# A change to a kernel

A Trainium2 kernel in Tile for eight cores. Each change is traced through the code before it is run; then its result is given, and at the end why.

## The inputs

From the reference program:

~~~python
D_MODEL = 1024
BATCH = 1
SEQ = 512
DEPTH = 2
HEAD_DIM = 64
N_HEADS = D_MODEL // HEAD_DIM
MOBA_HEADS = N_HEADS // 4
DIL_HEADS = N_HEADS - MOBA_HEADS
SB_HEAD_DIM = 128
SB_HEADS = D_MODEL // SB_HEAD_DIM
MOBA_BLOCK = 256
MOBA_TOPK = 3
DILATED_PAIRS = ((128, 1), (512, 4), (2048, 16))
Q_BLOCK = 128
SB_GROUP_BLOCKS = 8
SB_CUM = 64
FFN_DIM = ((8 * D_MODEL // 3 + 127) // 128) * 128
CONV_WIDTH = 3
ROPE_THETA = 10000.0
LN_EPS = 1e-5
N_EVEN = (DEPTH + 1) // 2
N_ODD = DEPTH // 2
DEEPNORM_ALPHA = (2 * DEPTH) ** 0.25
DEEPNORM_BETA = (8 * DEPTH) ** -0.25
kernel_name = "hybrid_moba_dilated_stickbreak_convffn"
_drawn_inputs = setup_float32
def setup_float32(seed: int = 0) -> dict:
    key = jax.random.key(0)
    ks = jax.random.split(key, 20)
    D, F = D_MODEL, FFN_DIM
    sd = D ** -0.5
    def qkv_weight(k0, n):
        a, b, c = jax.random.split(k0, 3)
        wq = jax.random.normal(a, (n, D, D), jnp.float32) * sd
        wk = jax.random.normal(b, (n, D, D), jnp.float32) * sd
        wv = jax.random.normal(c, (n, D, D), jnp.float32) * sd * DEEPNORM_BETA
        return jnp.concatenate([wq, wk, wv], axis=-1)
    return {
        "x": jax.random.normal(ks[0], (BATCH, SEQ, D), jnp.float32),
        "w_qkv_ab": qkv_weight(ks[1], N_EVEN),
        "w_o_ab": jax.random.normal(ks[2], (N_EVEN, D, D), jnp.float32) * sd * DEEPNORM_BETA,
        "w_qkv_c": qkv_weight(ks[3], N_ODD),
        "w_o_c": jax.random.normal(ks[4], (N_ODD, D, D), jnp.float32) * sd * DEEPNORM_BETA,
        "ln_mix_g": 1.0 + 0.02 * jax.random.normal(ks[5], (DEPTH, D), jnp.float32),
        "ln_mix_b": 0.02 * jax.random.normal(ks[6], (DEPTH, D), jnp.float32),
        "w_up": jax.random.normal(ks[7], (DEPTH, D, 2 * F), jnp.float32) * sd * DEEPNORM_BETA,
        "conv_w": jax.random.normal(ks[8], (DEPTH, CONV_WIDTH, 2 * F), jnp.float32) * CONV_WIDTH ** -0.5,
        "conv_b": 0.01 * jax.random.normal(ks[9], (DEPTH, 2 * F), jnp.float32),
        "w_down": jax.random.normal(ks[10], (DEPTH, F, D), jnp.float32) * F ** -0.5 * DEEPNORM_BETA,
        "ln_ffn_g": 1.0 + 0.02 * jax.random.normal(ks[11], (DEPTH, D), jnp.float32),
        "ln_ffn_b": 0.02 * jax.random.normal(ks[12], (DEPTH, D), jnp.float32),
    }
def setup_float32(seed=0):
    import zlib
    import numpy as np
    out = dict(_drawn_inputs(seed))
    spreads = {}
    factors = {'conv_b': 29.443}
    for name, (base, spread) in spreads.items():
        noise = np.random.default_rng([zlib.crc32(name.encode()), seed]).standard_normal(out[name].shape)
        drawn = base * np.exp(spread * noise) if base else spread * noise
        out[name] = __import__('jax').numpy.asarray(drawn.astype(out[name].dtype))
    for name, factor in factors.items():
        out[name] = (out[name] * factor).astype(out[name].dtype)
    return out
def setup_inputs():
    return {k: jnp.asarray(v).astype(jnp.bfloat16) for k, v in setup_float32(0).items()}
~~~

## The kernel

This version passes the check below. Parts that the changes do not touch are left out, as marked.

~~~python
import numpy as np
import ml_dtypes
from concourse import mybir, bass
import concourse.tile as tile
BF = mybir.dt.bfloat16
F32 = mybir.dt.float32
ACT = mybir.ActivationFunctionType
ALU = mybir.AluOpType
AX = mybir.AxisListType
G8 = [list(range(8))]
S, D, F = 512, 1024, 2816
FS = F // 8
ALPHA = float((2 * 2) ** 0.25)
EPS = 1e-5
NEG = -1.0e30
def input_shard_spec():
    return {}
def _tables():
    bf = ml_dtypes.bfloat16
    ident = np.eye(128, dtype=np.float32)
    rot = np.zeros((128, 128), np.float32)
    for h in range(2):
# ... lines 23 to 42 left out
    c = np.tile(np.cos(ang), (4, 1)).astype(np.float32)
    s = np.tile(np.sin(ang), (4, 1)).astype(np.float32)
    rope = np.stack([c, s], 1)
    return cst, masks, rope
def kernel(tc, ins, outs):
# ... lines 48 to 55 left out
    NOSYNC = mybir.DependencyInfo(mybir.DependencyClass.NoSync, mybir.DependencyReason.DATA)
    SYNC = mybir.DependencyInfo(mybir.DependencyClass.Sync, mybir.DependencyReason.DATA)
    with contextlib.ExitStack() as es:
        cp = es.enter_context(tc.sbuf_pool(name="const", bufs=1))
        wp = es.enter_context(tc.sbuf_pool(name="weights", bufs=1))
        ap = es.enter_context(tc.sbuf_pool(name="acts", bufs=1))
        w2p = es.enter_context(tc.sbuf_pool(name="work", bufs=2))
        w3p = es.enter_context(tc.sbuf_pool(name="work3", bufs=3))
        psu = [es.enter_context(tc.psum_pool(name=f"psu{h}", bufs=3)) for h in range(2)]
        pso = [es.enter_context(tc.psum_pool(name=f"pso{h}", bufs=1)) for h in range(2)]
        def psum_u(name, h, shape=(128, 512), dt=F32):
            return psu[h].tile(list(shape), dt, name=name, tag=f"u{h}")
        cst = cp.tile([128, 6, 128], BF, name="cst")
        xall = ap.tile([128, 2, 8 * 512], BF, name="xall", tag="xall")
        xn = xall[:, 0, :].rearrange("p (t d) -> p t d", t=4)
        xo = ap.tile([64, D], BF, name="xo")
        mask = cp.tile([128, 2, 512], BF, name="mask")
        rope = cp.tile([128, 2, 512], F32, name="rope")
# ... lines 74 to 76 left out
        pid = nc.sync.partition_id()
        wqkv, wo, wup, wdn = [None] * 2, [None] * 2, [None] * 2, [None] * 2
        def dma(after=None, **kw):
            d = nc.sync.dma_start(**kw)
            if after is not None:
                tc.add_manual_dep(d.ins, after.ins.name, SYNC, reason="load gate")
            return d
        def load_wqkv(l, after=None):
            src = ins["w_qkv_ab"] if l == 0 else ins["w_qkv_c"]
            w = wp.tile([128, 8, 3, 128], BF, name=f"wqkv{l}")
            for j in range(3):
                dma(after, out=w[:, :, j, :],
                    in_=src[0, :, bass.ds(pid * 128 + j * D, 128)].rearrange("(c p) n -> p c n", p=128))
            wqkv[l] = w
        def load_wo(l, after=None):
            src = ins["w_o_ab"] if l == 0 else ins["w_o_c"]
            w = wp.tile([128, 8, D], BF, name=f"wo{l}", tag=f"wo{l}")
            for h in range(4):
                dma(after, out=w[:, 2 * h:2 * h + 2, :],
                    in_=src[0, 256 * h:256 * h + 256, :].rearrange("(c p) n -> p c n", p=128))
            wo[l] = w
        def load_wup(l, j, after=None):
            if j == 0:
                wup[l] = wp.tile([128, 8, 2, FS], BF, name=f"wup{l}")
            dma(after, out=wup[l][:, :, j, :],
                in_=ins["w_up"][l, :, bass.ds(pid * FS + j * F, FS)].rearrange("(c p) n -> p c n", p=128))
        def load_wdn(l, after=None):
            w = wp.tile([128, 3, D], BF, name=f"wdn{l}")
            dma(after, out=w[:, 0:2, :], in_=ins["w_down"][l, bass.ds(pid * FS, 256), :].rearrange("(j p) d -> p j d", p=128))
            dma(after, out=w[0:96, 2, :], in_=ins["w_down"][l, bass.ds(pid * FS + 256, 96), :])
            wdn[l] = w
        pid_s = nc.gpsimd.partition_id()
        gbrow = cp.tile([2, D], BF, name="gbrow")
        nc.gpsimd.dma_start(out=gbrow[0:1, :], in_=ins["ln_ffn_g"][1:2, :])
        nc.gpsimd.dma_start(out=gbrow[1:2, :], in_=ins["ln_ffn_b"][1:2, :])
        prow = cp.tile([8, D], BF, name="prow")
        for i, n in enumerate(["ln_mix_g", "ln_mix_b", "ln_ffn_g", "ln_ffn_b"]):
            nc.gpsimd.dma_start(out=prow[2 * i:2 * i + 2, :], in_=ins[n][:, :])
        crow = cp.tile([16, FS], BF, name="crow")
        for j in range(2):
            nc.gpsimd.dma_start(out=crow[6 * j:6 * j + 6, :],
                in_=ins["conv_w"][:, :, bass.ds(pid_s * FS + j * F, FS)].rearrange("l j f -> (l j) f"))
            nc.gpsimd.dma_start(out=crow[12 + 2 * j:14 + 2 * j, :], in_=ins["conv_b"][:, bass.ds(pid_s * FS + j * F, FS)])
        load_wqkv(0)
        dma(out=rope[:], in_=rope_d[:, :, :])
        dma(out=mask[:], in_=mask_d[bass.ds(pid, 1), :, :, :].rearrange("o p a b -> (o p) a b"))
        for h in range(2):
            dma(out=xo[32 * h:32 * h + 32, :], in_=x_in[0, bass.ds(pid * 32 + 256 * h, 32), :])
        load_wo(0)
        load_wup(0, 0)
        load_wup(0, 1)
        dma(out=cst[:, 2:6, :], in_=cst_d[:, 2:6, :])
        ident = cst[:, 0, :]
        rot = cst[:, 1, :]
        tri = cst[:, 2, :]
        mones = cst[:, 3, :]
        strict = cst[:, 4, :]
        mean_w = cst[:, 5, :]
        one_t = cp.tile([128, 1], F32, name="one_t")
        lna_t = cp.tile([128, 1], F32, name="lna_t")
        nc.vector.memset(lna_t[:], float(np.log(ALPHA)))
        nc.vector.memset(one_t[:], 1.0)
        warm = cp.tile([128, 512], BF, name="warm")
        nc.vector.memset(warm[:], 0.0)
        vpad = ap.tile([128, 4, 4, 64], BF, name="vpad")
        nc.gpsimd.memset(vpad[:], 0.0)
        qpad = ap.tile([128, 2, 512], BF, name="qpad")
        nc.gpsimd.memset(qpad[:], 0.0)
        def warmup(n, name):
            ps = psum_u(f"warm_{name}", 0)
            for _ in range(n):
                nc.tensor.matmul(ps[:], lhsT=warm[:, 0:128], rhs=warm[:], start=True, stop=True)
        tab = {"pre": None, "name": None, "used": []}
        def table(name):
            if tab["name"] == name:
                return
            pre = nc.scalar.preload_act_table_set(name)
            for u in tab["used"]:
                tc.add_manual_dep(pre.ins, u.name, NOSYNC, reason="act table")
            tab.update(pre=pre, name=name, used=[])
        def act(o, i, func, **kw):
            table("silu_and_others" if func == ACT.Silu else "natural_log_exp_and_others")
            a_ = nc.scalar.activation(o, i, func, **kw)
            tc.add_manual_dep(a_.ins, tab["pre"].ins.name, NOSYNC, reason="act table")
            tab["used"].append(a_.ins)
            return a_
# ... lines 163 to 165 left out
        for c in range(8):
            pt = psum_u(f"xt{c}", c % 2, dt=BF)
            for t in range(4):
                nc.tensor.transpose(pt[:, t * 128:(t + 1) * 128], xn[:, t, c * 128:(c + 1) * 128], ident)
            if c % 2 == 0:
                nc.vector.tensor_copy(xT[:, c, :], pt[:])
            else:
                nc.scalar.copy(xT[:, c, :], pt[:])
        par = cp.tile([128, 8, 8], F32, name="par")
        cpm = cp.tile([128, 3, 16], F32, name="cpm")
        parb = cp.tile([128, 8, 8], BF, name="parb")
        gb = cp.tile([128, 8, 8, 32], BF, name="gb")
        ab = {i: cp.tile([128, 8, 32], F32, name=f"ab{i}") for i in (2, 3, 6)}
        ub = [ap.tile([128, 2, 514], BF, name=f"ub{c}") for c in range(3)]
        for c in range(3):
            nc.gpsimd.memset(ub[c][:, :, 0:2], 0.0)
        res0 = [ap.tile([128, 8, 32], F32, name=f"res0{h}") for h in range(2)]
        def setup_params():
            pt = psum_u("xo_t", 0, dt=BF)
            for c in range(8):
                nc.tensor.transpose(pt[:, c * 64:(c + 1) * 64], xo[:, c * 128:(c + 1) * 128], cst[0:64, 0, 0:64])
# ... lines 187 to 192 left out
            for c in range(3):
                n = 128 if c < 2 else 96
                nc.tensor.transpose(pp[0:n, 64 + c * 16:80 + c * 16], crow[:, c * 128:c * 128 + n], cst[0:16, 0, 0:16])
            nc.vector.tensor_copy(par[:].rearrange("p a b -> p (a b)"), pp[:, 0:64])
# ... lines 197 to 199 left out
            for i in range(8):
                nc.gpsimd.tensor_copy(gb[:, i, :, :], par[:, :, i:i + 1].broadcast_to([128, 8, 32]))
        def alpha_rows(i):
            nc.gpsimd.tensor_scalar(ab[i][:], par[:, :, i:i + 1].broadcast_to([128, 8, 32]), ALPHA, None, op0=ALU.mult)
        dgt = {}
        def conv_diags(l):
            c, n = 2, 96
            for j in range(2):
                for i in range(3):
                    d = cp.tile([128, 128], BF, name=f"dt{l}{j}{i}")
                    nc.vector.tensor_scalar(d[0:n, 0:n], ident[0:n, 0:n], cpm[0:n, c, 6 * j + 3 * l + i:6 * j + 3 * l + i + 1],
                                            None, op0=ALU.mult)
                    dgt[l, c, j, i] = d
        wrows = {}
        def weight_rows(name, w, gi, tiles):
            width = tiles[-1][1] + tiles[-1][2]
            t = cp.tile([2, width], BF, name=f"wr_{name}")
# ... lines 217 to 223 left out
            cols = w2p.tile([128, 16], BF, name=f"wcs_{name}", tag="wcs")
# ... lines 225 to 238 left out
        UPT = [((j, slice(c * 128, min(c * 128 + 128, FS))), j * FS + c * 128, 128 if c < 2 else 96)
               for j in range(2) for c in range(3)]
        QKT = [((j,), j * 128, 128) for j in range(3)]
        def exchange(dst, src, st, **pat):
            with tc.collective(replica_groups=G8, shared_outs=[dst], sems=1, stream=st) as cc:
                (r,) = cc.sems
                inc = cc.remote_dma_broadcast_einops(dst, src, remote_sem=r, **pat)
                cc.wait_inc(r, inc, acquire=[dst])
                return cc.last_trigger
        def a2a(dst, src, st):
            return exchange(dst, src, st, rearrange="R p S f -> S p R f")
        def allgather(dst, src, st):
            return exchange(dst, src, st, repeat="R p f -> S p R f")
        STR = ["sa", "sb"]
        STT = ["ta", "tb"]
        def stats(tag, yb, m_ps):
            sq = w2p.tile([128, 256], BF, name=f"sq_{tag}", tag="ln_sq")
# ... lines 256 to 261 left out
            nm = w2p.tile([128, 32], F32, name=f"nm_{tag}", tag="ln_nm")
            v = w2p.tile([128, 32], F32, name=f"v_{tag}", tag="ln_v")
            nc.vector.tensor_scalar(nm[:], st[:, 0:32], -1.0, None, op0=ALU.mult)
            nc.scalar.activation(v[:], st[:, 0:32], ACT.Square)
            nc.vector.tensor_tensor(v[:], st[:, 32:64], v[:], op=ALU.subtract)
            nc.vector.tensor_scalar(v[:], v[:], 0.0, EPS, op0=ALU.max, op1=ALU.add)
            act(v[:], v[:], ACT.Ln)
            return nm, v
        def norm_send(tag, h, m_ps, rx, gi, bi, last=False):
            yb = w2p.tile([128, 256], BF, name=f"yb_{tag}", tag="ln_yb")
            yg = w2p.tile([128, 256], BF, name=f"yg_{tag}", tag="ln_yg")
            xg = w2p.tile([128, 8, 8, 32], BF, name=f"xg_{tag}", tag="xg")
            rxf = rx[:].rearrange("p a b -> p (a b)")
            with tc.high_priority(offset=300):
                nc.vector.tensor_tensor(yb[:], rxf, m_ps[:, 0:256], op=ALU.add)
                yg_op = nc.vector.tensor_tensor(yg[:], yb[:], gb[:, gi, :, :].rearrange("p a b -> p (a b)"), op=ALU.mult)
            trig = allgather(xg[:].rearrange("p r c t -> p r (c t)"), yg[:], STR[h])
            yf = None
            if not last:
                yf = w2p.tile([128, 8, 32], F32, name=f"yf_{tag}", tag="ln_yf")
                with tc.issue_after(yg_op.ins):
                    nc.vector.tensor_tensor(yf[:].rearrange("p a b -> p (a b)"), rxf, m_ps[:, 0:256], op=ALU.add)
            return dict(tag=tag, h=h, m_ps=m_ps, gi=gi, bi=bi, yb=yb, yf=yf, xg=xg, trig=trig)
        def norm_stats(n):
            tag, h = n["tag"], n["h"]
            sg = w2p.tile([128, 8, 48], F32, name=f"sg_{tag}", tag="lsg")
            msg = w2p.tile([128, 48], F32, name=f"msg_{tag}", tag="msg")
            with tc.high_priority(offset=300):
                nm, v = stats(tag, n["yb"], n["m_ps"])
                act(msg[:, 0:32], v[:], ACT.Exp, scale=-0.5)
                act(msg[:, 32:48].bitcast(BF), v[:], ACT.Exp, scale=0.5)
                nc.vector.tensor_copy(msg[0:1, 32:48].bitcast(BF), nm[0:1, :])
            n["trig"] = allgather(sg[:], msg[:], STT[h])
            if n["yf"] is not None:
                ars = w2p.tile([128, 32], F32, name=f"ars_{tag}", tag="ln_ars")
                act(ars[:], v[:], ACT.Exp, scale=-0.5, bias=lna_t[:])
                n.update(nm=nm, ars=ars)
            return n["xg"], sg
        def residual(n, after):
            tag, h, yf = n["tag"], n["h"], n["yf"]
            rn = w2p.tile([128, 8, 32], F32, name=f"rn_{tag}", tag=f"ln_rn{h}")
            bc = [128, 8, 32]
            with tc.issue_after(after.ins):
                nc.gpsimd.tensor_tensor(yf[:], yf[:], n["nm"][:].unsqueeze(1).broadcast_to(bc), op=ALU.add)
                nc.gpsimd.tensor_tensor(yf[:], yf[:], n["ars"][:].unsqueeze(1).broadcast_to(bc), op=ALU.mult)
                nc.gpsimd.tensor_tensor(yf[:], yf[:], gb[:, n["gi"], :, :], op=ALU.mult)
                nc.gpsimd.tensor_tensor(rn[:], yf[:], ab[n["bi"]][:], op=ALU.add)
            return rn
        def rstd_of(sg, n=128):
            return sg[0:n, :, 0:32]
        def out_proj(l, h, o_ps, res):
            oT = w2p.tile([128, 256], BF, name=f"oT{l}{h}", tag="oT")
            nc.vector.tensor_copy(oT[:, 0:128], o_ps[:, 0:128])
            nc.scalar.copy(oT[:, 128:256], o_ps[:, 128:256])
            oA = w2p.tile([128, 8, 32], BF, name=f"oA{l}{h}", tag="oA")
            trig = a2a(oA[:], oT[:].rearrange("p (s f) -> p s f", s=8), STR[h])
            return oA, trig
        def out_mm(l, h, oA):
            m_ps = pso[h].tile([128, 512], F32, name=f"m{l}{h}", tag="o")
            for c in range(8):
                for r in range(8):
                    nc.tensor.matmul(m_ps[:, c * 32:(c + 1) * 32], lhsT=wo[l][:, r, c * 128:(c + 1) * 128], rhs=oA[:, r, :],
                                     start=(r == 0), stop=(r == 7))
            return m_ps
        def keep_warm(ps, n):
            for _ in range(n):
                nc.tensor.matmul(ps[:, 0:128], lhsT=warm[:, 0:128], rhs=warm[:, 0:128], start=True, stop=True,
                                 skip_group_check=True)
        ups = {}
        def up_mm(l, h, c, xs, js=(0, 1)):
            n = 128 if c < 2 else 96
            if 0 in js:
                if c == 0:
                    ups[l, h, "hT"] = w2p.tile([128, 3, 256], BF, name=f"hT{l}{h}", tag="hT")
                if (l, h, c) not in ups:
                    ups[l, h, c] = psum_u(f"up{l}{h}_{c}", h)
            ps = ups[l, h, c]
            for j in js:
                for k in range(8):
                    nc.tensor.matmul(ps[0:n, j * 256:(j + 1) * 256], lhsT=wup[l][:, k, j, c * 128:c * 128 + n],
                                     rhs=xs["xg"][:, :, k, :], start=(j == 0 and k == 0), stop=False, skip_group_check=True)
        def conv_taps(l, c, j):
            n = 128 if c < 2 else 96
            i = 6 * j + 3 * l
            return [cpm[0:n, c, i + t:i + t + 1] for t in range(3)], cpm[0:n, c, 12 + 2 * j + l:13 + 2 * j + l]
        def up_norm(l, h, c, sg):
            n = 128 if c < 2 else 96
            ps = ups[l, h, c]
            u = ub[c]
            for j in range(2):
                nc.tensor.matmul(ps[0:n, j * 256:(j + 1) * 256],
                                 lhsT=wrows[f"up{l}"][:, j * FS + c * 128:j * FS + c * 128 + n],
                                 rhs=sg[0:2, :, 32:48].bitcast(BF), start=False, stop=True, skip_group_check=True)
            nc.vector.tensor_tensor(u[0:n, :, 2 + 256 * h:258 + 256 * h].rearrange("p j (r t) -> p j r t", r=8),
                                    ps[0:n, :].rearrange("p (j r t) -> p j r t", j=2, r=8),
                                    rstd_of(sg, n).unsqueeze(1).broadcast_to([n, 2, 8, 32]), op=ALU.mult)
        def conv_vec(l, h, c):
            n = 128 if c < 2 else 96
            cvs = []
            for j in range(2):
                (w0, w1, w2), b = conv_taps(l, c, j)
                us = [ub[c][0:n, j, 256 * h + i:256 * h + i + 256] for i in range(3)]
                t = w3p.tile([128, 256], F32, name=f"ct{l}{h}{c}{j}", tag="ct")
                nc.scalar.activation(t[0:n, :], us[2], ACT.Identity, scale=w2, bias=b)
                nc.vector.scalar_tensor_tensor(t[0:n, :], us[1], w1, t[0:n, :], op0=ALU.mult, op1=ALU.add)
                if j == 0:
                    nc.vector.scalar_tensor_tensor(t[0:n, :], us[0], w0, t[0:n, :], op0=ALU.mult, op1=ALU.add)
                else:
                    o = w3p.tile([128, 256], BF, name=f"cv{l}{h}{c}", tag="cc")
                    nc.vector.scalar_tensor_tensor(o[0:n, :], us[0], w0, t[0:n, :], op0=ALU.mult, op1=ALU.add)
                    t = o
                cvs.append(t)
            ups[l, h, c, "cv"] = cvs
        def conv_silu(l, h, c):
            n = 128 if c < 2 else 96
            cvs = ups[l, h, c, "cv"]
            g = w3p.tile([128, 256], BF, name=f"sg{l}{h}_{c}", tag="sg")
            act(g[0:n, :], cvs[0][0:n, :], ACT.Silu)
            nc.vector.tensor_tensor(ups[l, h, "hT"][0:n, c, :], cvs[1][0:n, :], g[0:n, :], op=ALU.mult)
        def conv_pe(l, h, c):
            n = 128 if c < 2 else 96
            ps = ups[l, h, c]
            cvs = []
            for j in range(2):
                o = ps[0:n, j * 256:(j + 1) * 256]
                for i in range(3):
                    nc.tensor.matmul(o, lhsT=dgt[l, c, j, i][0:n, 0:n], rhs=ub[c][0:n, j, 256 * h + i:256 * h + i + 256],
                                     start=(i == 0), stop=(i == 2))
                cvs.append(o)
            g = w3p.tile([128, 256], BF, name=f"sg{l}{h}_{c}", tag="sg")
            act(g[0:n, :], cvs[0], ACT.Silu, bias=conv_taps(l, c, 0)[1])
            nc.vector.scalar_tensor_tensor(ups[l, h, "hT"][0:n, c, :], cvs[1], conv_taps(l, c, 1)[1], g[0:n, :],
                                           op0=ALU.add, op1=ALU.mult)
        def ffn_down(l, h):
            hT = ups[l, h, "hT"]
            sb = w2p.tile([128, 8, 8, 32], BF, name=f"sb{l}{h}", tag="sb")
            rb = w2p.tile([128, 8, 8, 32], BF, name=f"rb{l}{h}", tag="rb")
            for c2 in range(4):
                if c2 == 2:
                    yield None
                ps = psum_u(f"dn{l}{h}_{c2}", h)
                for ci in range(2):
                    c = 2 * c2 + ci
                    for j in range(3):
                        n = 128 if j < 2 else 96
                        nc.tensor.matmul(ps[:, ci * 256:(ci + 1) * 256], lhsT=wdn[l][0:n, j, c * 128:(c + 1) * 128],
                                         rhs=hT[0:n, j, :], start=(j == 0), stop=(j == 2))
                with tc.high_priority(offset=300):
                    src = ps[:].rearrange("p (c s t) -> p s c t", c=2, s=8)
                    if c2 % 2 == 0:
                        nc.scalar.copy(sb[:, :, 2 * c2:2 * c2 + 2, :], src)
                    else:
                        nc.vector.tensor_copy(sb[:, :, 2 * c2:2 * c2 + 2, :], src)
            trig = a2a(rb[:].rearrange("p r c t -> p r (c t)"), sb[:].rearrange("p s c t -> p s (c t)"), STR[h])
            yield rb, trig
        def ffn_reduce(l, h, rb):
            m_ps = pso[h].tile([128, 512], F32, name=f"f{l}{h}", tag="o")
            for r in range(8):
                nc.tensor.matmul(m_ps[:, 0:256], lhsT=ident, rhs=rb[:, r, :, :].rearrange("p c t -> p (c t)"),
                                 start=(r == 0), stop=(r == 7))
            return m_ps
        def proj0(j):
            ps = psum_u(f"qk{j}", j)
            for k in range(8):
                nc.tensor.matmul(ps[:], lhsT=wqkv[0][:, k, j, :], rhs=xT[:, k, :], start=(k == 0), stop=(k == 7))
            c1 = w2p.tile([128, 512], BF, name=f"rc{j}", tag="spt")
            s1 = w2p.tile([128, 512], BF, name=f"rs{j}", tag="a")
            nc.vector.tensor_tensor(c1[:], ps[:], rope[:, 0, :], op=ALU.mult)
            nc.vector.tensor_tensor(s1[:], ps[:], rope[:, 1, :], op=ALU.mult)
            return c1, s1
        def rope_mm(j, cs):
            p2 = psum_u(f"rp{j}", j)
            nc.tensor.matmul(p2[:], lhsT=ident, rhs=cs[0][:], start=True, stop=False)
            nc.tensor.matmul(p2[:], lhsT=rot, rhs=cs[1][:], start=False, stop=True)
            return p2
        kT = ap.tile([128, 512], BF, name="kT")
# ... lines 438 to 450 left out
        nmx = cp.tile([128, 8], F32, name="nmx")
        sm = cp.tile([128, 8], F32, name="sm")
        rs = cp.tile([128, 8], F32, name="rsm")
        def attn0(hf):
            o_ps = pso[hf].tile([128, 512], F32, name=f"oT0_{hf}", tag="o")
            qts = (0, 1) if hf == 0 else (2, 3)
            Ps, dgs = {}, {}
            for h in range(2):
                for qt in qts:
                    W = (qt + 1) * 128
# ... lines 461 to 468 left out
                    P = ap.tile([128, 512], BF, name=f"P{h}{qt}", tag=f"P{h}{qt}")
                    act(P[:, 0:W], s_ps[:, 0:W], ACT.Exp, bias=nmx[:, i:i + 1], accum_out=sm[:, i:i + 1])
                    nc.vector.reciprocal(rs[:, i:i + 1], sm[:, i:i + 1])
                    dg = ap.tile([128, 128], BF, name=f"dg{h}{qt}")
# ... lines 473 to 475 left out
        def attn0_pv(hf, st_):
# ... lines 477 to 479 left out
            def pv():
                h, kb, o0, PT = late.pop(0)
                nc.tensor.matmul(o_ps[:, o0:256], lhsT=vpad[:, kb, 2 * h:2 * h + 2, :].rearrange("p a b -> p (a b)"),
                                 rhs=PT[:, o0:256], start=(h == 0 and kb == 0), stop=(h == 1 and kb == nk - 1),
                                 skip_group_check=True)
            for h in range(2):
                for kb in range(nk):
# ... lines 487 to 492 left out
                    PT = w3p.tile([128, 256], BF, name=f"PT{hf}{h}{kb}", tag="cc")
# ... lines 494 to 512 left out
        m_a = out_mm(0, 0, oAa)
        na = norm_send("m00", 0, m_a, res0[0], 0, 2)
        rows0 = weight_rows("up0", wup[0], 0, UPT)
        next(rows0)
        xa = norm_stats(na)
        m_b = out_mm(0, 1, oAb)
        nb = norm_send("m01", 1, m_b, res0[1], 0, 2)
        conv_diags(0)
        def ffn(l, na, xa, mid1, mid2):
            mid1()
            nb, xb = mid2()
            conv_silu(l, 0, 0)
            up_norm(l, 0, 1, xa[1])
            conv_vec(l, 0, 1)
            conv_silu(l, 0, 1)
            up_mm(l, 0, 2, na)
            up_norm(l, 0, 2, xa[1])
            up_mm(l, 1, 0, nb)
            conv_pe(l, 0, 2)
            up_norm(l, 1, 0, xb[1])
            conv_vec(l, 1, 0)
            conv_silu(l, 1, 0)
            up_mm(l, 1, 1, nb)
            up_norm(l, 1, 1, xb[1])
            conv_vec(l, 1, 1)
            conv_silu(l, 1, 1)
            dn = ffn_down(l, 0)
            next(dn)
            pa, ta = next(dn)
            up_mm(l, 1, 2, nb)
            up_norm(l, 1, 2, xb[1])
            return pa, ta
        box = {}
        def mid1_0():
            up_mm(0, 0, 0, na, (0,))
            next(rows0)
            box["xb"] = norm_stats(nb)
            up_mm(0, 0, 0, na, (1,))
            next(rows0)
            box["ra"] = residual(na, nb["trig"])
            box["rb"] = residual(nb, nb["trig"])
            load_wdn(0, after=nb["trig"])
            load_wqkv(1, after=nb["trig"])
            load_wo(1, after=nb["trig"])
            load_wup(1, 0, after=nb["trig"])
            up_norm(0, 0, 0, xa[1])
            conv_vec(0, 0, 0)
            up_mm(0, 0, 1, na)
        pa, trig_pa = ffn(0, na, xa, mid1_0, lambda: (nb, box["xb"]))
        load_wup(1, 1, after=trig_pa)
# ... lines 563 to 565 left out
        m_a = ffn_reduce(0, 0, pa)
        alpha_rows(6)
        na = norm_send("f00", 0, m_a, box["ra"], 4, 6)
        dn = ffn_down(0, 1)
        next(dn)
        xa = norm_stats(na)
        pb, trig_pb = next(dn)
        next(rowsq)
        qT1 = ap.tile([128, 512], BF, name="qT1", tag="P00")
        kT1 = ap.tile([128, 512], BF, name="kT1", tag="P10")
        v1 = ap.tile([128, 4, 128], BF, name="v1", tag="P01")
        vT1 = ap.tile([128, 512], BF, name="vT1", tag="P11")
        def qkv1_mm(h, xg, j, ps=None):
            if ps is None:
                ps = psum_u(f"qkv1_{h}{j}", h)
            for k in range(8):
                nc.tensor.matmul(ps[:, 0:256], lhsT=wqkv[1][:, k, j, :], rhs=xg[:, :, k, :], start=(k == 0), stop=False)
            return ps
        def qkv1_norm(h, ps3, sg):
            cs = slice(256 * h, 256 * h + 256)
            for j in (2, 0, 1):
                ps = ps3[j]
                nc.tensor.matmul(ps[:, 0:256], lhsT=wrows["qkv"][:, j * 128:(j + 1) * 128], rhs=sg[0:2, :, 32:48].bitcast(BF),
                                 start=False, stop=True)
                dst = (qT1, kT1, vT1)[j][:, cs].rearrange("p (r t) -> p r t", r=8)
                src = ps[:, 0:256].rearrange("p (r t) -> p r t", r=8)
                if j == 0:
                    nc.vector.scalar_tensor_tensor(dst, src, float(128 ** -0.5), rstd_of(sg), op0=ALU.mult, op1=ALU.mult)
                else:
                    nc.vector.tensor_tensor(dst, src, rstd_of(sg), op=ALU.mult)
        def v1_transpose(h):
            pv1 = psum_u(f"v1p{h}", h, dt=BF)
            for t in range(2):
                nc.tensor.transpose(pv1[:, t * 128:(t + 1) * 128], vT1[:, (2 * h + t) * 128:(2 * h + t + 1) * 128], ident)
            nc.vector.tensor_copy(v1[:, 2 * h:2 * h + 2, :].rearrange("p a b -> p (a b)"), pv1[:, 0:256])
        def attn1_z(hf):
            Q0 = 256 * hf
            groups = [[1, 0]] if hf == 0 else [[3, 2], [1, 0]]
            o_ps = pso[hf].tile([128, 512], F32, name=f"oT1_{hf}", tag="o")
            zs, spans, sps = [], {}, []
            for gi, g in enumerate(groups):
                z = psum_u(f"z{hf}{gi}", hf)
                off = 0
                for n_, kb in enumerate(g):
                    q0 = max(Q0, kb * 128)
                    wd = Q0 + 256 - q0
                    spans[kb] = (gi, off, q0, wd)
                    diag = kb * 128 >= Q0
                    if diag:
                        nc.tensor.matmul(z[:, off:off + 128], lhsT=ident, rhs=strict, start=(n_ == 0), stop=False,
                                         skip_group_check=True)
                    nc.tensor.matmul(z[:, off:off + wd], lhsT=kT1[:, kb * 128:kb * 128 + 128], rhs=qT1[:, q0:q0 + wd],
                                     start=(n_ == 0 and not diag), stop=True, skip_group_check=True)
                    off += wd
                zs.append((z, off))
                mn = w2p.tile([128, 512], F32, name=f"mn{hf}{gi}", tag="mn")
                nc.vector.tensor_scalar(mn[:, 0:off], z[:, 0:off], 40.0, None, op0=ALU.min)
                act(mn[:, 0:off], mn[:, 0:off], ACT.Exp)
                act(mn[:, 0:off], mn[:, 0:off], ACT.Ln, bias=one_t[:])
                spt = w2p.tile([128, 512], BF, name=f"sp{hf}{gi}", tag="spt")
                nc.vector.tensor_tensor(spt[:, 0:off], mn[:, 0:off], z[:, 0:off], op=ALU.max)
                sps.append(spt)
            return dict(hf=hf, Q0=Q0, groups=groups, o=o_ps, zs=zs, spans=spans, sps=sps, a=[])
        def attn1_cum(t, gi):
# ... lines 630 to 639 left out
            a = w2p.tile([128, 512], BF, name=f"a{hf}{gi}", tag="a")
            act(a[:, 0:Wt], z[:, 0:Wt], ACT.Exp)
            t["a"].append(a)
        def attn1_av(t, gi):
            for kb in t["groups"][gi]:
                _, off, q0, wd = t["spans"][kb]
                nc.tensor.matmul(t["o"][:, q0 - t["Q0"]:256], lhsT=v1[:, kb, :], rhs=t["a"][gi][:, off:off + wd],
                                 start=(gi == 0 and kb == t["groups"][0][0]), stop=(kb == 0), skip_group_check=True)
        qa = [qkv1_mm(0, na["xg"], j) for j in range(3)]
        qkv1_norm(0, qa, xa[1])
        m_b = ffn_reduce(0, 1, pb)
        nb = norm_send("f01", 1, m_b, box["rb"], 4, 6)
# ... lines 652 to 655 left out
        xb = norm_stats(nb)
        ra = residual(na, nb["trig"])
        rb = residual(nb, nb["trig"])
        rows1 = weight_rows("up1", wup[1], 1, UPT)
        next(rows1)
        next(rows1)
        keep_warm(q0, 14)
        attn1_cum(ta, 0)
        next(rows1)
        attn1_av(ta, 0)
        oAa, _ = out_proj(1, 0, ta["o"], None)
        qb = [qkv1_mm(1, nb["xg"], j, q0 if j == 0 else None) for j in range(3)]
        conv_diags(1)
        alpha_rows(3)
        qkv1_norm(1, qb, xb[1])
        m_a = out_mm(1, 0, oAa)
        na = norm_send("m10", 0, m_a, ra, 1, 3)
        load_wdn(1, after=na["trig"])
        v1_transpose(1)
        tb = attn1_z(1)
        ups[1, 0, 0] = psum_u("up10_0", 0)
        keep_warm(ups[1, 0, 0], 6)
        xa = norm_stats(na)
        keep_warm(ups[1, 0, 0], 26)
        attn1_cum(tb, 0)
        up_mm(1, 0, 0, na, (0,))
        attn1_cum(tb, 1)
        attn1_av(tb, 0)
        up_mm(1, 0, 0, na, (1,))
        attn1_av(tb, 1)
        oAb, _ = out_proj(1, 1, tb["o"], None)
        def mid1_1():
            up_norm(1, 0, 0, xa[1])
            conv_vec(1, 0, 0)
            up_mm(1, 0, 1, na)
            m_b = out_mm(1, 1, oAb)
            box["nb"] = norm_send("m11", 1, m_b, rb, 1, 3)
        def mid2_1():
            nb = box["nb"]
            ups[1, 0, 2] = psum_u("up10_2", 0)
            keep_warm(ups[1, 0, 2], 22)
            xb = norm_stats(nb)
            box["ra"] = residual(na, nb["trig"])
            box["rb"] = residual(nb, nb["trig"])
            return nb, xb
        pa, _ = ffn(1, na, xa, mid1_1, mid2_1)
        xcs, outs_ps = {}, {}
        def finish_mm(h, n, banks):
            xc = w2p.tile([128, 8, 256], BF, name=f"xc{h}", tag="sb")
            xg = n["xg"]
            for tt in range(2):
                nc.vector.tensor_copy(xc[:, :, tt * 128:(tt + 1) * 128].rearrange("p c (r t) -> p c r t", r=4),
                                      xg[:, 4 * tt:4 * tt + 4, :, :].rearrange("p r c t -> p c r t"))
            xcs[h] = xc, [finish_t(h, q, xc) for q in range(banks)]
        def finish_t(h, q, xc):
            tt, dd = q // 2, q % 2
            po = outs_ps.pop((h, q), None)
            if po is None:
                po = psum_u(f"out{h}{q}", h if tt == 0 else 0)
            for i in range(4):
                nc.tensor.matmul(po[:, i * 128:(i + 1) * 128], lhsT=xc[:, 4 * dd + i, tt * 128:(tt + 1) * 128], rhs=ident,
                                 start=(i == 0), stop=False, skip_group_check=True)
            return po
        def finish(h, sg):
            xc, pos = xcs[h]
            rows = w2p.tile([2, 256], BF, name=f"rows{h}", tag="oT")
            rr = w2p.tile([1, 256], F32, name=f"rr{h}", tag="ln_rn0")
            rt = cp.tile([128, 2], F32, name=f"rt{h}")
            on = w2p.tile([128, 2, D], BF, name=f"on{h}", tag="rb")
            nc.vector.tensor_copy(rr[:].rearrange("p (r t) -> p r t", r=8), sg[0:1, :, 0:32])
            nc.scalar.copy(rows[:].rearrange("p (r t) -> p r t", r=8), sg[0:2, :, 32:48].bitcast(BF))
            pr = pso[h].tile([128, 512], F32, name=f"rt_ps{h}", tag="o")
            for t2 in range(2):
                nc.tensor.matmul(pr[:, t2:t2 + 1], lhsT=rr[:, t2 * 128:(t2 + 1) * 128], rhs=one_t[0:1, :], start=True, stop=True)
            nc.vector.tensor_copy(rt[:], pr[:, 0:2])
            for q in range(4):
                tt, dd = q // 2, q % 2
                if q >= len(pos):
                    pos.append(finish_t(h, q, xc))
                po = pos[q]
                nc.tensor.matmul(po[:], lhsT=rows[:, tt * 128:(tt + 1) * 128], rhs=gbrow[:, dd * 512:(dd + 1) * 512],
                                 start=False, stop=True, skip_group_check=True)
                dst = on[:, tt, dd * 512:(dd + 1) * 512]
                if dd == 0:
                    nc.scalar.mul(dst, po[:], rt[:, tt:tt + 1])
                else:
                    nc.vector.tensor_scalar(dst, po[:], rt[:, tt:tt + 1], None, op0=ALU.mult)
                t0 = 256 * h + 128 * tt
                nc.sync.dma_start(out=out[0, t0:t0 + 128, dd * 512:(dd + 1) * 512], in_=dst)
        conv_pe(1, 1, 2)
        m_a = ffn_reduce(1, 0, pa)
        na = norm_send("f10", 0, m_a, box["ra"], 5, 7, last=True)
        dn = ffn_down(1, 1)
        next(dn)
        xa = norm_stats(na)
        pb, _ = next(dn)
        outs_ps[0, 0] = psum_u("out00", 0)
        keep_warm(outs_ps[0, 0], 18)
        finish_mm(0, na, 3)
        outs_ps[1, 0] = psum_u("out10", 1)
        keep_warm(outs_ps[1, 0], 14)
        m_b = ffn_reduce(1, 1, pb)
        nb = norm_send("f11", 1, m_b, box["rb"], 5, 7, last=True)
        keep_warm(outs_ps[1, 0], 10)
        xb = norm_stats(nb)
        keep_warm(outs_ps[1, 0], 8)
        finish(0, xa[1])
        keep_warm(outs_ps[1, 0], 18)
        finish_mm(1, nb, 4)
        finish(1, xb[1])
~~~

## The check

Each version is built for the chip and then run in the instruction-level simulator with its race detector on. The run must end, and the outputs must be finite and agree with the reference within bounds. A version can fail by a data race, a semaphore race, a deadlock, NaN or inf, wrong values, a read of memory that it has not written, or a refusal by the build. The simulator fills memory that was never written with NaN and refuses most reads of bytes that still belong to an earlier tile. Tile gives a tile its slot at its first write; tiles of one tag take their slots in the order in which the code first writes them, while other ready work may be reordered; a deadlock over slots is found when the kernel is built.

## Change 1, to the kernel above

~~~diff
--- before.py
+++ after.py
@@ -126,6 +126,12 @@
         load_wup(0, 0)
         load_wup(0, 1)
         dma(out=cst[:, 2:6, :], in_=cst_d[:, 2:6, :])
+        gbm = cp.tile([2, 128], BF, name="gbm")
+        gfo = cp.tile([1, 128], BF, name="gfo")
+        own = bass.ds(pid * 128, 128)
+        dma(out=gbm[0:1, :], in_=ins["ln_mix_g"][1:2, own])
+        dma(out=gbm[1:2, :], in_=ins["ln_mix_b"][1:2, own])
+        dma(out=gfo[:], in_=ins["ln_ffn_g"][1:2, own])
         ident = cst[:, 0, :]
         rot = cst[:, 1, :]
         tri = cst[:, 2, :]
@@ -175,7 +181,7 @@
         cpm = cp.tile([128, 3, 16], F32, name="cpm")
         parb = cp.tile([128, 8, 8], BF, name="parb")
         gb = cp.tile([128, 8, 8, 32], BF, name="gb")
-        ab = {i: cp.tile([128, 8, 32], F32, name=f"ab{i}") for i in (2, 3, 6)}
+        ab = {i: cp.tile([128, 8, 32], F32, name=f"ab{i}") for i in (2, 6)}
         ub = [ap.tile([128, 2, 514], BF, name=f"ub{c}") for c in range(3)]
         for c in range(3):
             nc.gpsimd.memset(ub[c][:, :, 0:2], 0.0)
@@ -201,6 +207,9 @@
                 nc.gpsimd.tensor_copy(gb[:, i, :, :], par[:, :, i:i + 1].broadcast_to([128, 8, 32]))
         def alpha_rows(i):
             nc.gpsimd.tensor_scalar(ab[i][:], par[:, :, i:i + 1].broadcast_to([128, 8, 32]), ALPHA, None, op0=ALU.mult)
+        eps_t = cp.tile([128, 1], F32, name="eps_t")
+        nc.gpsimd.memset(eps_t[:], EPS)
+        gown = cp.tile([128, 128], BF, name="gown")
         dgt = {}
         def conv_diags(l):
             c, n = 2, 96
@@ -414,10 +423,58 @@
                         nc.vector.tensor_copy(sb[:, :, 2 * c2:2 * c2 + 2, :], src)
             trig = a2a(rb[:].rearrange("p r c t -> p r (c t)"), sb[:].rearrange("p s c t -> p s (c t)"), STR[h])
             yield rb, trig
+        def ffn_down_tok(l, h):
+            hT = ups[l, h, "hT"]
+            sb = w2p.tile([128, 8, 2, 128], BF, name=f"sb{l}{h}", tag="sb")
+            rb = w2p.tile([128, 8, 256], BF, name=f"rb{l}{h}", tag="rb")
+            for q in range(4):
+                tt, dd = q // 2, q % 2
+                if q == 2:
+                    yield None
+                ps = psum_u(f"dn{l}{h}_{q}", h)
+                for j in range(3):
+                    n = 128 if j < 2 else 96
+                    nc.tensor.matmul(ps[:], lhsT=hT[0:n, j, tt * 128:(tt + 1) * 128],
+                                     rhs=wdn[l][0:n, j, dd * 512:(dd + 1) * 512], start=(j == 0), stop=(j == 2))
+                with tc.high_priority(offset=300):
+                    src = ps[:].rearrange("p (s f) -> p s f", s=4)
+                    if q % 2 == 0:
+                        nc.scalar.copy(sb[:, 4 * dd:4 * dd + 4, tt, :], src)
+                    else:
+                        nc.vector.tensor_copy(sb[:, 4 * dd:4 * dd + 4, tt, :], src)
+            trig = a2a(rb[:], sb[:].rearrange("p s a b -> p s (a b)"), STR[h])
+            yield rb, trig
+        def resid_tok(h, n, sg, after):
+            xw = w2p.tile([128, 8, 1, 32], BF, name=f"xw{h}", tag="oA")
+            rows = w2p.tile([2, 256], BF, name=f"rrow{h}", tag="ln_yg")
+            rr = w2p.tile([1, 256], F32, name=f"rr{h}", tag=f"ln_rn{h}")
+            rt = cp.tile([128, 2], F32, name=f"rxt{h}")
+            rx = cp.tile([128, 2, 128], F32, name=f"rx{h}")
+            with tc.issue_after(after.ins):
+                nc.gpsimd.tensor_copy(xw[:], n["xg"][:, :, bass.ds(pid_s, 1), :])
+                nc.gpsimd.tensor_copy(rows[:].rearrange("p (r t) -> p r t", r=8), sg[0:2, :, 32:48].bitcast(BF))
+                nc.gpsimd.tensor_copy(rr[:].rearrange("p (r t) -> p r t", r=8), sg[0:1, :, 0:32])
+            ps = pso[h].tile([128, 512], F32, name=f"rxp{h}", tag="o")
+            xf = xw[:].rearrange("p r o t -> p (r o t)")
+            for tt in range(2):
+                o = ps[:, tt * 128:(tt + 1) * 128]
+                nc.tensor.matmul(o, lhsT=xf[:, tt * 128:(tt + 1) * 128], rhs=ident, start=True, stop=False, skip_group_check=True)
+                nc.tensor.matmul(o, lhsT=rows[:, tt * 128:(tt + 1) * 128], rhs=gbm[:], start=False, stop=True,
+                                 skip_group_check=True)
+                nc.tensor.matmul(ps[:, 256 + tt:257 + tt], lhsT=rr[:, tt * 128:(tt + 1) * 128], rhs=one_t[0:1, :],
+                                 start=True, stop=True, skip_group_check=True)
+            if h == 0:
+                nc.tensor.matmul(ps[:, 384:512], lhsT=mones[0:1, :], rhs=gfo[:], start=True, stop=True, skip_group_check=True)
+                nc.vector.tensor_scalar(gown[:], ps[:, 384:512], -1.0, None, op0=ALU.mult)
+            nc.vector.tensor_scalar(rt[:], ps[:, 256:258], ALPHA, None, op0=ALU.mult)
+            for tt in range(2):
+                nc.vector.tensor_scalar(rx[:, tt, :], ps[:, tt * 128:(tt + 1) * 128], rt[:, tt:tt + 1], None, op0=ALU.mult)
+            return rx
         def ffn_reduce(l, h, rb):
             m_ps = pso[h].tile([128, 512], F32, name=f"f{l}{h}", tag="o")
             for r in range(8):
-                nc.tensor.matmul(m_ps[:, 0:256], lhsT=ident, rhs=rb[:, r, :, :].rearrange("p c t -> p (c t)"),
+                src = rb[:, r, :, :].rearrange("p c t -> p (c t)") if l == 0 else rb[:, r, :]
+                nc.tensor.matmul(m_ps[:, 0:256], lhsT=ident, rhs=src,
                                  start=(r == 0), stop=(r == 7))
             return m_ps
         def proj0(j):
@@ -536,11 +593,15 @@
             up_norm(l, 1, 1, xb[1])
             conv_vec(l, 1, 1)
             conv_silu(l, 1, 1)
-            dn = ffn_down(l, 0)
+            if l == 1:
+                box["rx0"] = resid_tok(0, na, xa[1], nb["trig"])
+            dn = ffn_down(l, 0) if l == 0 else ffn_down_tok(l, 0)
             next(dn)
             pa, ta = next(dn)
             up_mm(l, 1, 2, nb)
             up_norm(l, 1, 2, xb[1])
+            if l == 1:
+                box["rx1"] = resid_tok(1, nb, xb[1], nb["trig"])
             return pa, ta
         box = {}
         def mid1_0():
@@ -666,10 +727,9 @@
         oAa, _ = out_proj(1, 0, ta["o"], None)
         qb = [qkv1_mm(1, nb["xg"], j, q0 if j == 0 else None) for j in range(3)]
         conv_diags(1)
-        alpha_rows(3)
         qkv1_norm(1, qb, xb[1])
         m_a = out_mm(1, 0, oAa)
-        na = norm_send("m10", 0, m_a, ra, 1, 3)
+        na = norm_send("m10", 0, m_a, ra, 1, 3, last=True)
         load_wdn(1, after=na["trig"])
         v1_transpose(1)
         tb = attn1_z(1)
@@ -689,49 +749,73 @@
             conv_vec(1, 0, 0)
             up_mm(1, 0, 1, na)
             m_b = out_mm(1, 1, oAb)
-            box["nb"] = norm_send("m11", 1, m_b, rb, 1, 3)
+            box["nb"] = norm_send("m11", 1, m_b, rb, 1, 3, last=True)
         def mid2_1():
             nb = box["nb"]
             ups[1, 0, 2] = psum_u("up10_2", 0)
             keep_warm(ups[1, 0, 2], 22)
             xb = norm_stats(nb)
-            box["ra"] = residual(na, nb["trig"])
-            box["rb"] = residual(nb, nb["trig"])
             return nb, xb
         pa, _ = ffn(1, na, xa, mid1_1, mid2_1)
-        xcs, outs_ps = {}, {}
-        def finish_mm(h, n, banks):
-            xc = w2p.tile([128, 8, 256], BF, name=f"xc{h}", tag="sb")
-            xg = n["xg"]
+        outs_ps = {}
+        def tok_send(h, m_ps, rx):
+            y = w2p.tile([128, 2, 128], BF, name=f"y{h}", tag="ln_yb")
+            sq = w2p.tile([128, 2, 128], BF, name=f"ysq{h}", tag="ln_sq")
+            msg = w2p.tile([128, 132], F32, name=f"ymsg{h}", tag="ymsg")
+            ya = w2p.tile([128, 8, 132], F32, name=f"ya{h}", tag="xg")
+            sums = msg[:, 128:132]
+            with tc.high_priority(offset=300):
+                for tt in range(2):
+                    nc.vector.scalar_tensor_tensor(y[:, tt, :], m_ps[:, tt * 128:(tt + 1) * 128], 1.0, rx[:, tt, :],
+                                                   op0=ALU.mult, op1=ALU.add, accum_out=sums[:, tt:tt + 1])
+                    nc.scalar.activation(sq[:, tt, :], y[:, tt, :], ACT.Square, accum_out=sums[:, 2 + tt:3 + tt])
+                nc.vector.tensor_tensor(msg[:, 0:128].bitcast(BF).rearrange("p (a b) -> p a b", a=2), y[:],
+                                        gown[:].unsqueeze(1).broadcast_to([128, 2, 128]), op=ALU.mult)
+            allgather(ya[:], msg[:], STR[h])
+            return ya
+        def finish_mm(h, ya):
+            pos = []
+            for q in range(4):
+                tt, dd = q // 2, q % 2
+                po = outs_ps.pop((h, q), None)
+                if po is None:
+                    po = psum_u(f"out{h}{q}", h if tt == 0 else 0)
+                nc.tensor.matmul(po[:].rearrange("p (r f) -> p r f", r=4), lhsT=ident,
+                                 rhs=ya[:, 4 * dd:4 * dd + 4, tt * 64:(tt + 1) * 64].bitcast(BF),
+                                 start=True, stop=False, skip_group_check=True)
+                pos.append(po)
+                if h == 0 and q == 2:
+                    break
+            return pos
+        def finish_rows(h, ya):
+            ss = cp.tile([128, 4], F32, name=f"ss{h}")
+            d = cp.tile([128, 2], F32, name=f"sd{h}")
+            rt = cp.tile([128, 2], F32, name=f"rt{h}")
+            sr = cp.tile([128, 2, 2], BF, name=f"sr{h}")
+            rows = cp.tile([2, 256], BF, name=f"rows{h}")
+            nc.vector.tensor_reduce(ss[:], ya[:, :, 128:132].rearrange("p r k -> p k r"), axis=AX.X, op=ALU.add)
+            nc.vector.scalar_tensor_tensor(d[:], ss[:, 0:2], -1.0 / D, ss[:, 0:2], op0=ALU.mult, op1=ALU.mult)
+            nc.vector.tensor_tensor(d[:], d[:], ss[:, 2:4], op=ALU.add)
+            nc.vector.tensor_scalar(d[:], d[:], 0.0, 1.0 / D, op0=ALU.max, op1=ALU.mult)
+            act(d[:], d[:], ACT.Ln, bias=eps_t[:])
+            nc.vector.tensor_scalar(sr[:, :, 0], ss[:, 0:2], -1.0 / D, None, op0=ALU.mult)
+            act(sr[:, :, 1], d[:], ACT.Exp, scale=0.5)
+            act(rt[:], d[:], ACT.Exp, scale=-0.5)
+            pr = pso[h].tile([128, 1024], BF, name=f"rt_ps{h}", tag="o")
             for tt in range(2):
-                nc.vector.tensor_copy(xc[:, :, tt * 128:(tt + 1) * 128].rearrange("p c (r t) -> p c r t", r=4),
-                                      xg[:, 4 * tt:4 * tt + 4, :, :].rearrange("p r c t -> p c r t"))
-            xcs[h] = xc, [finish_t(h, q, xc) for q in range(banks)]
-        def finish_t(h, q, xc):
-            tt, dd = q // 2, q % 2
-            po = outs_ps.pop((h, q), None)
-            if po is None:
-                po = psum_u(f"out{h}{q}", h if tt == 0 else 0)
-            for i in range(4):
-                nc.tensor.matmul(po[:, i * 128:(i + 1) * 128], lhsT=xc[:, 4 * dd + i, tt * 128:(tt + 1) * 128], rhs=ident,
-                                 start=(i == 0), stop=False, skip_group_check=True)
-            return po
-        def finish(h, sg):
-            xc, pos = xcs[h]
-            rows = w2p.tile([2, 256], BF, name=f"rows{h}", tag="oT")
-            rr = w2p.tile([1, 256], F32, name=f"rr{h}", tag="ln_rn0")
-            rt = cp.tile([128, 2], F32, name=f"rt{h}")
+                nc.tensor.transpose(pr[0:2, tt * 128:(tt + 1) * 128], sr[:, tt, :], ident)
+            nc.vector.tensor_copy(rows[:], pr[0:2, 0:256])
+            return rows, rt
+        def finish(h, ya, pos, rows, rt):
             on = w2p.tile([128, 2, D], BF, name=f"on{h}", tag="rb")
-            nc.vector.tensor_copy(rr[:].rearrange("p (r t) -> p r t", r=8), sg[0:1, :, 0:32])
-            nc.scalar.copy(rows[:].rearrange("p (r t) -> p r t", r=8), sg[0:2, :, 32:48].bitcast(BF))
-            pr = pso[h].tile([128, 512], F32, name=f"rt_ps{h}", tag="o")
-            for t2 in range(2):
-                nc.tensor.matmul(pr[:, t2:t2 + 1], lhsT=rr[:, t2 * 128:(t2 + 1) * 128], rhs=one_t[0:1, :], start=True, stop=True)
-            nc.vector.tensor_copy(rt[:], pr[:, 0:2])
             for q in range(4):
                 tt, dd = q // 2, q % 2
                 if q >= len(pos):
-                    pos.append(finish_t(h, q, xc))
+                    po = psum_u(f"out{h}{q}", 0)
+                    nc.tensor.matmul(po[:].rearrange("p (r f) -> p r f", r=4), lhsT=ident,
+                                     rhs=ya[:, 4 * dd:4 * dd + 4, tt * 64:(tt + 1) * 64].bitcast(BF),
+                                     start=True, stop=False, skip_group_check=True)
+                    pos.append(po)
                 po = pos[q]
                 nc.tensor.matmul(po[:], lhsT=rows[:, tt * 128:(tt + 1) * 128], rhs=gbrow[:, dd * 512:(dd + 1) * 512],
                                  start=False, stop=True, skip_group_check=True)
@@ -744,22 +828,20 @@
                 nc.sync.dma_start(out=out[0, t0:t0 + 128, dd * 512:(dd + 1) * 512], in_=dst)
         conv_pe(1, 1, 2)
         m_a = ffn_reduce(1, 0, pa)
-        na = norm_send("f10", 0, m_a, box["ra"], 5, 7, last=True)
-        dn = ffn_down(1, 1)
+        ya = tok_send(0, m_a, box["rx0"])
+        dn = ffn_down_tok(1, 1)
         next(dn)
-        xa = norm_stats(na)
         pb, _ = next(dn)
         outs_ps[0, 0] = psum_u("out00", 0)
-        keep_warm(outs_ps[0, 0], 18)
-        finish_mm(0, na, 3)
+        keep_warm(outs_ps[0, 0], 10)
+        pos0 = finish_mm(0, ya)
+        rows, rt = finish_rows(0, ya)
         outs_ps[1, 0] = psum_u("out10", 1)
-        keep_warm(outs_ps[1, 0], 14)
+        keep_warm(outs_ps[1, 0], 10)
         m_b = ffn_reduce(1, 1, pb)
-        nb = norm_send("f11", 1, m_b, box["rb"], 5, 7, last=True)
-        keep_warm(outs_ps[1, 0], 10)
-        xb = norm_stats(nb)
-        keep_warm(outs_ps[1, 0], 8)
-        finish(0, xa[1])
-        keep_warm(outs_ps[1, 0], 18)
-        finish_mm(1, nb, 4)
-        finish(1, xb[1])
+        yb = tok_send(1, m_b, box["rx1"])
+        finish(0, ya, pos0, rows, rt)
+        keep_warm(outs_ps[1, 0], 40)
+        pos1 = finish_mm(1, yb)
+        rows, rt = finish_rows(1, yb)
+        finish(1, yb, pos1, rows, rt)
~~~

### Trace

1. Hunks in order.
 - Loads: new const tiles `gbm` [2,128], `gfo` [1,128], three DMAs on the sync queue sliced by `own`.
 - `ab` loses key 3.
 - `eps_t`, `gown` added.
 - New `ffn_down_tok` (tags `sb`, `rb`, banks `u{h}`), `resid_tok` (tags `oA`, `ln_yg`, `ln_rn{h}`, bank `o`), and a branch in `ffn_reduce`.
 - `ffn` calls these for l == 1; `alpha_rows(3)` goes; m10 and m11 get `last=True`; the layer-1 `residual` calls go.
 - Tail: `tok_send` (tags `ln_yb`, `ln_sq`, `ymsg`, `xg`), `finish_mm`, `finish_rows`, `finish` replace the feature-major ending and its statistics gathers.

2. Loads. `own = bass.ds(pid * 128, 128)` ends at 7·128+128 = 1024, the width of D. `gbm` rows 0 and 1 and `gfo` are each fully written before use. `pid` is the sync engine's value and `dma` issues from sync.

3. Does anything still need `ab[3]` or `yf`? `residual` reads `n["yf"]`, `n["nm"]`, `ab[n["bi"]]`; the surviving calls are m00/m01 (bi 2) and f00/f01 (bi 6). For m10/m11 `yf` is None, so `norm_stats` skips `ars`. The index 3 is only stored. `setup_params` is partly left out, so an `ab` use there is not judged.

4. `ffn_down_tok`, q=0: tt=0, dd=0; lhsT `hT[0:n, j, 0:128]` is [n,128], rhs `wdn[..., 0:512]`, output [128,512] fp32, exactly one bank. q=1: dd=1, columns 512:1024. q=3: tt=1, dd=1. The j=2 pass uses n=96, matching the 96 rows loaded. `src` becomes [128,4,128] and lands in `sb[:, 4dd:4dd+4, tt, :]`, so four q fill all 8·2·128 elements. The exchange gives `rb` [128,8,256]: partition = token, r = sender, free = (tt, own feature). `ffn_reduce` for l=1 takes `rb[:, r, :]`, 256 columns; the sum over r is the full down projection for chunk pid.

5. `resid_tok` arithmetic. `xg[:, :, bass.ds(pid_s, 1), :]` is [128,8,1,32], token 32r+t, feature pid·128+p. Multiplying by `ident` with `xf` stationary gives [token, feature] of y·g. `rows` holds −mean and std from `sg[0:2, :, 32:48]`, since `msg` row 0 was overwritten by `nm` and row 1 keeps exp(0.5·v). With `gbm` the sum is y·g − mean·g + std·b; times rstd·ALPHA from `rt` it is ALPHA·LN, what the old `residual` computed. GpSimd touches only SBUF here; `pid_s` is its own value.

6. Do the `start=True` matmuls in the one `rxp` bank spoil each other? Order: tt=0 start, then accumulate, then column 256 start; tt=1 the same; then 384:512 start. The Trainium skill's PSUM page says a start clears the bank's written bits and not its data. Each pair is complete before the next start, so no pending accumulation is lost.

7. `gown` is −1.0 × (`mones[0:1,:]` × `gfo`), which equals g if `mones` is all −1. `_tables` is partly left out, so the name alone suggests the value; no verdict is rested on it. `gown` is written at h == 0, before either `tok_send` reads it.

8. Pool slots in first-write order.
 - `oA`: oA10, oA11, xw0, xw1; xw0 follows `out_mm(1, 0)`, xw1 follows `out_mm(1, 1)`.
 - `ln_yg`: yg of m10, m11, then rrow0, rrow1, after the sends.
 - `ln_rn0`: m00, f00, rr0; `ln_rn1` alike.
 - `xg`: m10, m11, ya0, ya1; ya0 needs `up_mm(1,0,*)` and xw0 finished, ya1 needs `up_mm(1,1,2)` and xw1. None of these reads depends on ya0 or ya1.
 - `rb`: rb10, rb11, on0, on1; on0 follows `ffn_reduce(1, 0)`.
 - `pso[0]`: m10, rxp0, f10, rt_ps0; `pso[1]`: m11, rxp1, f11, rt_ps1. Both m tiles have passed `norm_stats` before their rxp.

9. Could `u0` deadlock with three slots? `finish_mm(0)` holds out00, out01, out02 and breaks at q == 2. In `finish(0)`, out00 is evacuated before q=3 first writes out03. Then out12 and out13 come after out01 and out02 have been read. `u1` holds only out10 and out11. The order closes without a cycle.

10. `tok_send`. `msg` [128,132]: bitcast columns 0:128 hold 256 bf16; 128:130 get DVE sums, 130:132 the ScalarE square sums. All 132 are written before the gather. `ya` is [128,8,132] F32, 4224 bytes. The DVE op has one PSUM input and one SBUF input, as the PSUM page requires. Whether the builder takes `accum_out` on `scalar_tensor_tensor` is not settled by any printed line; the accumulator is F32, and the meaning is taken to be a row sum.

11. `finish_mm`: `ya[:, 4dd:4dd+4, tt*64:(tt+1)*64].bitcast(BF)` is [128,4,128], matching `po` as (4,128). `keep_warm` on the same bank precedes the `start=True`; the following rows matmul uses `start=False` with no start between in that bank.

12. `finish_rows`: ss = [S0, S1, Q0, Q1]; d = −S²/D + Q, clipped, /D = variance; Ln with `eps_t`; sr = (−mean, std); rt = rstd. The transpose takes [128,2] to [2,128] in bf16, and the tile [128,1024] BF is 2048 bytes, one bank. Runs are 128 long from even starts, so pairs are aligned words; the second transpose leaves the first's data. `rows` with `gbrow` (g, b) and `rt` gives the layer norm.

13. Space. Growth: const 256+256+4+256+2048+1024+about 80, less 1024; work 256+1056; about 4.1 KiB. Visible tiles before: weights 79872, const about 28000, acts about 42000, work about 51400, work3 6144; about 207400. After: about 211,600 of about 212,800, leaving about 1,200 bytes for padding and left-out tiles. Their sizes are unknown, so the total cannot be closed.

14. Precision. The residual now comes from bf16 `xg` rather than fp32 `yf`: relative error near 2^-8, of the order the main path already carries through `yb` and `yg`. `act` still gates tables for Ln and Exp; Square is issued outside `act`, as in `stats`.

15. Weighing: no fault followed to a failure. The riskiest new access is the remote gather into `ya` over the slot of `xg_m10`, closed by the tile order of step 8 and `acquire=[dst]`. Residual doubt lies in the accumulator operand, the space remainder and `mones`. The forecast is that the version should pass.

Verdict before the run: it passes the check (chance of passing: 77 in 100).

### Result

The version passed the check.

## Why change 1 passed

A near version deadlocked:

~~~text
concourse.bass_interp.DeadlockException: Deadlock detected!
Tile sg_m11_1832 (needed by I-1862, InstRemoteDMABroadcastHostgenTriggerAnt from kernel.py::252) is waiting for a slot of tag 'lsg' of pool 'work' (bufs=2); all of that tag's slots are held by sg_f01_1306, sg_m10_1603.
Tile gown_1485 (needed by I-1486, InstMatmult from kernel.py::729) is waiting for a slot of tag 'u1' of pool 'psu1' (bufs=3); all of that tag's slots are held by qkv1_10_1291, qkv1_11_1455, qkv1_12_1464.
If the tiles on a line above must be live at the same time, raise bufs= for their tag or give some of them another tag.
[cut]
~~~

From that version to this one (the hunks that bear on the fault; 6 others are left out):

~~~diff
--- before.py
+++ after.py
@@ -465,4 +464,7 @@
                 nc.tensor.matmul(ps[:, 256 + tt:257 + tt], lhsT=rr[:, tt * 128:(tt + 1) * 128], rhs=one_t[0:1, :],
                                  start=True, stop=True, skip_group_check=True)
+            if h == 0:
+                nc.tensor.matmul(ps[:, 384:512], lhsT=mones[0:1, :], rhs=gfo[:], start=True, stop=True, skip_group_check=True)
+                nc.vector.tensor_scalar(gown[:], ps[:, 384:512], -1.0, None, op0=ALU.mult)
             nc.vector.tensor_scalar(rt[:], ps[:, 256:258], ALPHA, None, op0=ALU.mult)
             for tt in range(2):
@@ -726,7 +728,4 @@
         qb = [qkv1_mm(1, nb["xg"], j, q0 if j == 0 else None) for j in range(3)]
         conv_diags(1)
-        pg = psum_u("gown", 1)
-        nc.tensor.matmul(pg[:, 0:128], lhsT=mones[0:1, :], rhs=gfo[:], start=True, stop=True)
-        nc.vector.tensor_scalar(gown[:], pg[:, 0:128], -1.0, None, op0=ALU.mult)
         qkv1_norm(1, qb, xb[1])
         m_a = out_mm(1, 0, oAa)
~~~

The easiest place to break is the u1 tag while `qb` is live. psu1 has three slots. `qb = [qkv1_mm(1, nb["xg"], j, q0 if j == 0 else None) for j in range(3)]` keeps three banks open, which only `qkv1_norm(1, qb, xb[1])` finishes and copies out.

The near version put `pg = psum_u("gown", 1)` and its matmul between those two lines. Its message names this: gown waits for u1, held by qkv1_10, qkv1_11 and qkv1_12. Their last readers stand after the gown matmul in the code; likely the tensor queue keeps that order. The lsg line is likely a consequence: sg_f01 is read as `xb[1]` by that same norm, so sg_m11 finds no slot. The message is cut, so this link is not proven.

Here those lines are gone. `if h == 0:` in `resid_tok` writes gown's product into columns 384:512 of rxp0, a tag "o" bank of pso[0] that is taken anyway. Its predecessor m10 was last read by `norm_send` and `norm_stats`, before it in the code, and its DVE readers come before f10. No u1 tile is added between `qb` and its norm. The rule comes from the check's slot statement and the message.

On a chip. No chip run of this version is shown, and a pass in the simulator leaves that open.

The trace in hindsight. The forecast was right. Step 15 credits too much to `acquire=[dst]`: it makes this core's later reads and writes of `ya` wait for the count, and does not hold a peer's push off the old slot. Steps 7 and 8 come nearest the real point: step 7 places gown before `tok_send`, and step 8 orders pso[0] as m10, rxp0, f10, rt_ps0. The trace never counted u1 at `qb`, where all three slots are live, nor lsg, so its deadlock check in step 9 covers only the tail. Recounted: growth 2900 + 1312 = 4212 bytes, `ya` 4224 bytes, so step 10 and the growth in step 13 stand. Step 7 left the value of `mones` open and rested no verdict on its name. The pass settles, for build and simulator, the accumulator operand of step 10, the space remainder of step 13, the sign of `mones` and the step 14 precision against the bounds.

To carry over. When a change adds a small one-off PSUM product, count the tag's live tiles at that point in the code: if all slots are held by tiles whose last readers come later, the new tile can deadlock the build. Spare columns of a bank already taken need no slot.
